# Row-max kernel: an explicit step plan, a new split of loads and shared rows, and results and last-row pieces moved into the ring tile

A Trainium2 kernel in Tile, reviewed for correctness before it was run.

## The reference

~~~python
import numpy as np
def setup_inputs():
    batch, seq, dim = 32, 512, 1024
    return {
        "x": np.random.randn(batch, seq, dim).astype(np.float32),
    }
def reference(x: np.ndarray) -> np.ndarray:
    return np.max(x, axis=-1).astype(np.float32)
import numpy as _np_drawn
_drawn = setup_inputs
def setup_inputs():
    _np_drawn.random.seed(38369560)
    return _drawn()
~~~

## The kernel before

This version passed the check below.

~~~python
from contextlib import ExitStack
import concourse.bass as bass
import concourse.tile as tile
from concourse import bass_isa, bass_utils, mybir
from concourse._compat import with_exitstack
F32 = mybir.dt.float32
BLOCKS = [
    [15, 15, 15, 14, 12, 11, 9, 8, 7, 6],
    [4, 3, 2, 2, 1, 1, 1],
]
RING = 46
SHARED = {7: (2, 3), 9: (4, 4), 11: (3, 3), 13: (2, 3), 16: (1, 1)}
TENSOR = [
    ("turn", 7, 0), ("back", 7, 0), ("turn", 9, 0), ("turn", 9, 1),
    ("back", 9, 0), ("turn", 11, 0), ("turn", 11, 1), ("back", 9, 1),
    ("turn", 13, 0), ("back", 11, 0), ("back", 11, 1), ("turn", 16, 0),
    ("back", 13, 0), ("back", 16, 0),
]
MERGE = {8: (7,), 12: (9,), 15: (11,), 18: (13, 16)}
NOSYNC = mybir.DependencyInfo(mybir.DependencyClass.NoSync, mybir.DependencyReason.DATA)
SYNC = mybir.DependencyInfo(mybir.DependencyClass.Sync, mybir.DependencyReason.DATA)
@with_exitstack
def kernel_body(
    ctx: ExitStack,
    tc: tile.TileContext,
    x: bass.AP,
    out: bass.AP,
):
    nc = tc.nc
    P = 128
    X = mybir.AxisListType.X
    ALU = mybir.AluOpType
    xf = x.flatten_outer_dims()
    N, D = xf.shape
    H = D // 2
    C = D // P
    I = N // P
    of = out.flatten_outer_dims()
    once = ctx.enter_context(tc.tile_pool(name="once", bufs=1))
    turned = ctx.enter_context(tc.tile_pool(name="turned", bufs=2))
    allr = ctx.enter_context(tc.tile_pool(name="allr", bufs=2))
    psum = ctx.enter_context(tc.tile_pool(name="psum", bufs=2, space=bass.MemoryType.PSUM))
    psmall = ctx.enter_context(tc.tile_pool(name="psmall", bufs=4, space=bass.MemoryType.PSUM))
    ring = once.tile([P, RING, D], F32)
    W = 336
    K = W - 1
    AT = I + 16
    MID = AT + K + W + 17
    res = once.tile([P, MID + D - W], F32)
    latest = {}
    def in_turn(engine, inst):
        if engine in latest:
            tc.add_manual_dep(inst.ins, latest[engine].ins.name, NOSYNC, reason="in turn")
        latest[engine] = inst
        return inst
    ident = once.tile([P, P], F32)
    colno = once.tile([P, P], F32)
    rowno = once.tile([P, 32], F32)
    in_turn("DVE", nc.vector.memset(ident, 1.0))
    in_turn("DVE", nc.vector.memset(rowno, 0.0))
    in_turn("DVE", nc.vector.tensor_tensor_scan(
        out=colno, data0=ident, data1=ident, initial=-1.0, op0=ALU.add, op1=ALU.mult))
    in_turn("DVE", nc.vector.transpose(out=rowno, in_=colno[:, :32]))
    for q in range(1, P // 32):
        part = rowno[q * 32:(q + 1) * 32, 0:1]
        in_turn("DVE", nc.vector.tensor_scalar(
            out=part, in0=part, scalar1=float(q * 32), scalar2=None, op0=ALU.add))
    in_turn("DVE", nc.vector.tensor_scalar(
        out=ident, in0=colno, scalar1=rowno[:, 0:1], scalar2=None, op0=ALU.is_equal))
    loads = []
    first = at = 0
    views = []
    for sizes in BLOCKS:
        S = sum(sizes) + 2 * (sizes is BLOCKS[-1])
        xb = xf[first * P:(first + S) * P, :].rearrange("(p i) d -> p i d", p=P)
        dst = bass.AP(tensor=of.tensor, offset=of.offset + first * P, ap=[[S, P], [1, S]])
        views.append((dst, res[:, first:first + S]))
        b = 0
        for n in sizes:
            if at + n > RING:
                at = 0
            loads.append((at, n, xb[:, b:b + n, :], first + b))
            at += n
            b += n
        first += S
    assert first == I
    def chunks(j):
        m, parts = SHARED[j]
        per = max(1, C // parts)
        return [(r, min(per, m - r)) for r in range(0, m, per)]
    def rows(j):
        start, n, _, _ = loads[j]
        return ring[:, start:start + n, :]
    tops = {}
    backs = {}
    def turn(j, c):
        m, parts = SHARED[j]
        r, q = chunks(j)[c]
        W = q * parts * P
        ps = psum.tile([P, D], F32)
        for i in range(q):
            for c0 in range(parts):
                k = i * parts + c0
                in_turn("PE", nc.tensor.transpose(
                    out=ps[:, k * P:(k + 1) * P],
                    in_=rows(j)[:, loads[j][1] - m + r + i, c0 * P:(c0 + 1) * P],
                    identity=ident,
                ))
        sb = turned.tile([P, D], F32)
        in_turn("ACT", nc.scalar.copy(out=sb[:, :W], in_=ps[:, :W]))
        top = allr.tile([P, D], F32)
        in_turn("POOL", nc.gpsimd.partition_all_reduce(
            top[:, :W], sb[:, :W], P, bass_isa.ReduceOp.max))
        tops[j, c] = top
    def share(j):
        m, parts = SHARED[j]
        if j not in backs:
            fetched = psmall.tile([P, parts + (parts < C), m], F32)
            backs[j] = fetched
        return backs[j]
    def back(j, c):
        m, parts = SHARED[j]
        r, q = chunks(j)[c]
        for i in range(q):
            for c0 in range(parts):
                k = i * parts + c0
                in_turn("PE", nc.tensor.transpose(
                    out=share(j)[:, c0, r + i:r + i + 1],
                    in_=tops[j, c][0:1, k * P:(k + 1) * P],
                    identity=ident[0:1, 0:1],
                ))
    def maximum(out, in_):
        return in_turn("DVE", nc.vector.reduce_max(out=out, in_=in_, axis=X))
    def merge(j):
        for i in MERGE.get(j, ()):
            _, k, _, c0 = loads[i]
            q, _ = SHARED[i]
            maximum(res[:, c0 + k - q:c0 + k], share(i).rearrange("p k m -> p m k"))
    issued = done = 0
    todo = list(TENSOR)
    for j in range(len(loads)):
        while issued < len(loads) and issued < j + 3:
            start, n, src, _ = loads[issued]
            held = any(s < start + n and start < s + k for s, k, _, _ in loads[j:issued])
            if held:
                break
            nc.sync.dma_start(out=rows(issued), in_=src)
            issued += 1
        while todo and todo[0][1] < (j if todo[0][0] == "back" else issued):
            what, i, c = todo.pop(0)
            (turn if what == "turn" else back)(i, c)
        _, n, _, col = loads[j]
        m, parts = SHARED.get(j, (0, 0))
        if n > m:
            maximum(res[:, col:col + n - m], rows(j)[:, :n - m, :])
        if m and parts < C:
            maximum(share(j)[:, parts, :], rows(j)[:, n - m:, parts * P:])
        merge(j)
    for what, i, c in todo:
        assert what == "back"
        back(i, c)
    if at + 1 > RING:
        at = 0
    piece = ring[:, at, :D - K]
    nc.sync.dma_start(out=piece, in_=xb[:, S - 2, :D - K])
    pair = xb[:, S - 2:, :].rearrange("p i d -> p (i d)")
    nc.sync.dma_start(out=res[:, AT:AT + K + W], in_=pair[:, D - K:D + W])
    nc.sync.dma_start(out=res[:, MID:], in_=pair[:, D + W:])
    latest_row = maximum(res[:, AT - 1:AT], piece)
    merge(len(loads))
    maximum(
        bass.AP(tensor=res.tensor, offset=res.offset + I - 2,
                ap=[list(res.ap[0]), [MID - 1 - (I - 2), 2]]),
        res[:, AT - 1:AT + K + W].rearrange("p (r k) -> p r k", r=2))
    merge(len(loads) + 1)
    maximum(res[:, I - 1:I], res[:, MID - 1:])
    for p, q in ((0, 48), (48, 96), (96, P)):
        store = nc.scalar.dma_start(out=views[0][0][p:q], in_=views[0][1][p:q])
        tc.add_manual_dep(store.ins, latest_row.ins.name, SYNC, reason="behind the loads")
    nc.scalar.dma_start(out=views[1][0], in_=views[1][1])
_INS = ['x']
_OUTS = [((32, 512), 'float32')]
def kernel(**inputs):
    import numpy as _np
    import concourse.bacc as _bacc
    import concourse.tile as _tile
    from concourse import mybir as _mybir
    from concourse.bass_utils import run_bass_kernel_spmd as _run
    nc = _bacc.Bacc("TRN2", target_bir_lowering=False, num_devices=1)
    arrays, args = {}, []
    for name in _INS:
        a = _np.ascontiguousarray(inputs[name])
        if a.dtype.kind in "iu":
            a = a.astype(_np.int64)
        arrays[f"in_{name}_dram"] = a
        args.append(nc.dram_tensor(f"in_{name}_dram", a.shape, _mybir.dt.from_np(a.dtype), kind="ExternalInput").ap())
    for i, (shape, dtype) in enumerate(_OUTS):
        dt = _mybir.dt.from_np(_np.dtype(dtype))
        args.append(nc.dram_tensor(f"out_{i}_dram", shape, dt, kind="ExternalOutput").ap())
    with _tile.TileContext(nc) as tc:
        kernel_body(tc, *args)
    r = _run(nc, [arrays], core_ids=[0])
    got = tuple(r.results[0][f"out_{i}_dram"] for i in range(len(_OUTS)))
    return got[0]
~~~

## The change

The kernel takes the maximum of each 1024-wide row. VectorE does most rows, and TensorE, ScalarE and GpSimd take some 128-column chunks of later rows through transpose, partition all-reduce and transpose back. The new version replaces the window and merge tables with one `PLAN` listing every direct, partial, turn, back, merge and final step, and issues a load once all planned readers of the ring rows it overwrites have been emitted. The results now live in the first `I` columns of the ring tile. The last two rows arrive as four pieces placed so that each second half is reduced together with the maximum of the first.

~~~diff
--- before.py
+++ after.py
@@ -4,20 +4,18 @@
 from concourse import bass_isa, bass_utils, mybir
 from concourse._compat import with_exitstack
 F32 = mybir.dt.float32
 BLOCKS = [
-    [15, 15, 15, 14, 12, 11, 9, 8, 7, 6],
+    [16, 15, 15, 13, 12, 11, 9, 8, 7, 6],
     [4, 3, 2, 2, 1, 1, 1],
 ]
-RING = 46
-SHARED = {7: (2, 3), 9: (4, 4), 11: (3, 3), 13: (2, 3), 16: (1, 1)}
-TENSOR = [
-    ("turn", 7, 0), ("back", 7, 0), ("turn", 9, 0), ("turn", 9, 1),
-    ("back", 9, 0), ("turn", 11, 0), ("turn", 11, 1), ("back", 9, 1),
-    ("turn", 13, 0), ("back", 11, 0), ("back", 11, 1), ("turn", 16, 0),
-    ("back", 13, 0), ("back", 16, 0),
-]
-MERGE = {8: (7,), 12: (9,), 15: (11,), 18: (13, 16)}
+RING = 47
+SHARED = {8: (2, 5), 9: (3, 2), 10: (4, 2), 11: (1, 8), 13: (2, 1), 14: (1, 4), 16: (1, 2)}
+PIECES = [(576, 448), (516, 508)]
+PLAN = """
+    d0 d1 d2 d3 d4 d5 d6 d7 t0 d8 t1 b0 p8 b1 m8 t2 d9 p9 t3 p10 b2 t4 m9 d11 b3 d12 m10 p13
+    t5 t6 p14 b4 d15 b5 m11 m13 p16 t7 f0 b6 f1 f2 b7 m14 f3 m16
+""".split()
 NOSYNC = mybir.DependencyInfo(mybir.DependencyClass.NoSync, mybir.DependencyReason.DATA)
 SYNC = mybir.DependencyInfo(mybir.DependencyClass.Sync, mybir.DependencyReason.DATA)
 @with_exitstack
 def kernel_body(
@@ -31,29 +29,26 @@
     X = mybir.AxisListType.X
     ALU = mybir.AluOpType
     xf = x.flatten_outer_dims()
     N, D = xf.shape
-    H = D // 2
     C = D // P
     I = N // P
     of = out.flatten_outer_dims()
     once = ctx.enter_context(tc.tile_pool(name="once", bufs=1))
     turned = ctx.enter_context(tc.tile_pool(name="turned", bufs=2))
     allr = ctx.enter_context(tc.tile_pool(name="allr", bufs=2))
     psum = ctx.enter_context(tc.tile_pool(name="psum", bufs=2, space=bass.MemoryType.PSUM))
     psmall = ctx.enter_context(tc.tile_pool(name="psmall", bufs=4, space=bass.MemoryType.PSUM))
-    ring = once.tile([P, RING, D], F32)
-    W = 336
-    K = W - 1
-    AT = I + 16
-    MID = AT + K + W + 17
-    res = once.tile([P, MID + D - W], F32)
+    ring = once.tile([P, I + RING * D], F32)
+    res = ring[:, :I]
     latest = {}
     def in_turn(engine, inst):
         if engine in latest:
             tc.add_manual_dep(inst.ins, latest[engine].ins.name, NOSYNC, reason="in turn")
         latest[engine] = inst
         return inst
+    def maximum(out, in_):
+        return in_turn("DVE", nc.vector.reduce_max(out=out, in_=in_, axis=X))
     ident = once.tile([P, P], F32)
     colno = once.tile([P, P], F32)
     rowno = once.tile([P, 32], F32)
     in_turn("DVE", nc.vector.memset(ident, 1.0))
@@ -64,15 +59,16 @@
     for q in range(1, P // 32):
         part = rowno[q * 32:(q + 1) * 32, 0:1]
         in_turn("DVE", nc.vector.tensor_scalar(
             out=part, in0=part, scalar1=float(q * 32), scalar2=None, op0=ALU.add))
-    in_turn("DVE", nc.vector.tensor_scalar(
+    identity = in_turn("DVE", nc.vector.tensor_scalar(
         out=ident, in0=colno, scalar1=rowno[:, 0:1], scalar2=None, op0=ALU.is_equal))
     loads = []
+    views = []
+    last = len(PIECES)
     first = at = 0
-    views = []
     for sizes in BLOCKS:
-        S = sum(sizes) + 2 * (sizes is BLOCKS[-1])
+        S = sum(sizes) + last * (sizes is BLOCKS[-1])
         xb = xf[first * P:(first + S) * P, :].rearrange("(p i) d -> p i d", p=P)
         dst = bass.AP(tensor=of.tensor, offset=of.offset + first * P, ap=[[S, P], [1, S]])
         views.append((dst, res[:, first:first + S]))
         b = 0
@@ -83,101 +79,123 @@
             at += n
             b += n
         first += S
     assert first == I
-    def chunks(j):
-        m, parts = SHARED[j]
+    shared = [SHARED.get(j, (0, C)) for j in range(len(loads))]
+    chunks = []
+    for j, (m, parts) in enumerate(shared):
         per = max(1, C // parts)
-        return [(r, min(per, m - r)) for r in range(0, m, per)]
+        chunks += [(j, r, min(per, m - r)) for r in range(0, m, per)]
     def rows(j):
         start, n, _, _ = loads[j]
-        return ring[:, start:start + n, :]
+        return ring[:, I + start * D:I + (start + n) * D].rearrange("p (i d) -> p i d", d=D)
     tops = {}
-    backs = {}
-    def turn(j, c):
-        m, parts = SHARED[j]
-        r, q = chunks(j)[c]
+    fetched = {}
+    def share(j):
+        m, parts = shared[j]
+        if j not in fetched:
+            got = psmall.tile([P, parts + (parts < C), m], F32)
+            fetched[j] = got
+        return fetched[j]
+    def turn(k):
+        j, r, q = chunks[k]
+        m, parts = shared[j]
         W = q * parts * P
         ps = psum.tile([P, D], F32)
         for i in range(q):
-            for c0 in range(parts):
-                k = i * parts + c0
+            for c in range(parts):
+                w = (i * parts + c) * P
                 in_turn("PE", nc.tensor.transpose(
-                    out=ps[:, k * P:(k + 1) * P],
-                    in_=rows(j)[:, loads[j][1] - m + r + i, c0 * P:(c0 + 1) * P],
+                    out=ps[:, w:w + P],
+                    in_=rows(j)[:, loads[j][1] - m + r + i, c * P:(c + 1) * P],
                     identity=ident,
                 ))
         sb = turned.tile([P, D], F32)
         in_turn("ACT", nc.scalar.copy(out=sb[:, :W], in_=ps[:, :W]))
         top = allr.tile([P, D], F32)
         in_turn("POOL", nc.gpsimd.partition_all_reduce(
             top[:, :W], sb[:, :W], P, bass_isa.ReduceOp.max))
-        tops[j, c] = top
-    def share(j):
-        m, parts = SHARED[j]
-        if j not in backs:
-            fetched = psmall.tile([P, parts + (parts < C), m], F32)
-            backs[j] = fetched
-        return backs[j]
-    def back(j, c):
-        m, parts = SHARED[j]
-        r, q = chunks(j)[c]
+        tops[k] = top
+    def back(k):
+        j, r, q = chunks[k]
+        parts = shared[j][1]
         for i in range(q):
-            for c0 in range(parts):
-                k = i * parts + c0
+            for c in range(parts):
+                w = (i * parts + c) * P
                 in_turn("PE", nc.tensor.transpose(
-                    out=share(j)[:, c0, r + i:r + i + 1],
-                    in_=tops[j, c][0:1, k * P:(k + 1) * P],
+                    out=share(j)[:, c, r + i:r + i + 1],
+                    in_=tops[k][0:1, w:w + P],
                     identity=ident[0:1, 0:1],
                 ))
-    def maximum(out, in_):
-        return in_turn("DVE", nc.vector.reduce_max(out=out, in_=in_, axis=X))
+    def direct(j):
+        _, n, _, col = loads[j]
+        k = n - shared[j][0]
+        maximum(res[:, col:col + k], rows(j)[:, :k, :])
+    def partial(j):
+        m, parts = shared[j]
+        maximum(share(j)[:, parts, :], rows(j)[:, loads[j][1] - m:, parts * P:])
     def merge(j):
-        for i in MERGE.get(j, ()):
-            _, k, _, c0 = loads[i]
-            q, _ = SHARED[i]
-            maximum(res[:, c0 + k - q:c0 + k], share(i).rearrange("p k m -> p m k"))
-    issued = done = 0
-    todo = list(TENSOR)
-    for j in range(len(loads)):
-        while issued < len(loads) and issued < j + 3:
+        _, n, _, col = loads[j]
+        maximum(res[:, col + n - shared[j][0]:col + n], share(j).rearrange("p k m -> p m k"))
+    at = at if at + 3 <= RING else 0
+    pieces = []
+    tail = []
+    room = I + at * D
+    for r, widths in enumerate(PIECES):
+        c = 0
+        for q, w in enumerate(widths):
+            room = -(-(room + 1) // 16) * 16
+            pieces.append((ring[:, room:room + w], xb[:, S - last + r, c:c + w]))
+            if tail and q:
+                tail[-1] = (ring[:, room - 1:room], tail[-1][1])
+            tail.append((res[:, I - last + r:I - last + r + 1],
+                         ring[:, room - (q > 0):room + w]))
+            room += w
+            c += w
+        assert c == D
+    assert room <= I + (at + 3) * D
+    readers = [0] * len(loads)
+    for step in PLAN:
+        if step[0] in "dp":
+            readers[int(step[1:])] += 1
+        elif step[0] == "t":
+            readers[chunks[int(step[1:])][0]] += 1
+    issued = 0
+    behind = None
+    def issue():
+        nonlocal issued
+        while issued < len(loads):
             start, n, src, _ = loads[issued]
-            held = any(s < start + n and start < s + k for s, k, _, _ in loads[j:issued])
-            if held:
-                break
-            nc.sync.dma_start(out=rows(issued), in_=src)
+            if any(readers[j] and s < start + n and start < s + k
+                   for j, (s, k, _, _) in enumerate(loads[:issued])):
+                return
+            load = nc.sync.dma_start(out=rows(issued), in_=src)
             issued += 1
-        while todo and todo[0][1] < (j if todo[0][0] == "back" else issued):
-            what, i, c = todo.pop(0)
-            (turn if what == "turn" else back)(i, c)
-        _, n, _, col = loads[j]
-        m, parts = SHARED.get(j, (0, 0))
-        if n > m:
-            maximum(res[:, col:col + n - m], rows(j)[:, :n - m, :])
-        if m and parts < C:
-            maximum(share(j)[:, parts, :], rows(j)[:, n - m:, parts * P:])
-        merge(j)
-    for what, i, c in todo:
-        assert what == "back"
-        back(i, c)
-    if at + 1 > RING:
-        at = 0
-    piece = ring[:, at, :D - K]
-    nc.sync.dma_start(out=piece, in_=xb[:, S - 2, :D - K])
-    pair = xb[:, S - 2:, :].rearrange("p i d -> p (i d)")
-    nc.sync.dma_start(out=res[:, AT:AT + K + W], in_=pair[:, D - K:D + W])
-    nc.sync.dma_start(out=res[:, MID:], in_=pair[:, D + W:])
-    latest_row = maximum(res[:, AT - 1:AT], piece)
-    merge(len(loads))
-    maximum(
-        bass.AP(tensor=res.tensor, offset=res.offset + I - 2,
-                ap=[list(res.ap[0]), [MID - 1 - (I - 2), 2]]),
-        res[:, AT - 1:AT + K + W].rearrange("p (r k) -> p r k", r=2))
-    merge(len(loads) + 1)
-    maximum(res[:, I - 1:I], res[:, MID - 1:])
+        if any(readers[j] and s < at + 3 and at < s + k for j, (s, k, _, _) in enumerate(loads)):
+            return
+        while pieces:
+            nc.sync.dma_start(out=pieces[0][0], in_=pieces[0][1])
+            pieces.pop(0)
+    for step in PLAN:
+        issue()
+        kind, k = step[0], int(step[1:])
+        if kind in "dp":
+            (direct if kind == "d" else partial)(k)
+            readers[k] -= 1
+        elif kind == "t":
+            turn(k)
+            readers[chunks[k][0]] -= 1
+        elif kind == "b":
+            back(k)
+        elif kind == "m":
+            merge(k)
+        else:
+            inst = maximum(*tail[k])
+            if behind is None:
+                behind = inst
     for p, q in ((0, 48), (48, 96), (96, P)):
         store = nc.scalar.dma_start(out=views[0][0][p:q], in_=views[0][1][p:q])
-        tc.add_manual_dep(store.ins, latest_row.ins.name, SYNC, reason="behind the loads")
+        tc.add_manual_dep(store.ins, behind.ins.name, SYNC, reason="behind the loads")
     nc.scalar.dma_start(out=views[1][0], in_=views[1][1])
 _INS = ['x']
 _OUTS = [((32, 512), 'float32')]
 def kernel(**inputs):
~~~

## The check

The check is the build for the chip, then a run in the instruction-level simulator with its race detector on. The run must end, and the outputs must be finite and agree with the reference within bounds. The ways it can end:

A. it passes
B. a data race: two accesses to the same memory (SBUF, PSUM or DRAM) that nothing orders, a PSUM bank conflict among them
C. a semaphore race: a wait that different increments can meet, or an increment or clear that is not ordered with a wait and can change what the wait sees
D. deadlock or hang: instructions wait on each other for ever, whether the build finds the cycle, the simulator stops, or the run times out
E. NaN or inf turns up in an output or on the way
F. wrong values: finite, but they differ from the reference by more than the check allows
G. a read of memory that was never written or still holds another tile's data, or an access out of bounds
H. the build refuses the kernel: no space, an operand or instruction that the hardware rules do not allow, or a check of the builder such as low-precision accumulation
I. the chip stops the program with an error

## The review, before the run

**Ring reuse (least trusted).** Starts and lengths come out as j0 (0,16), j1 (16,15), j2 (31,15), j3 (0,13), j4 (13,12), j5 (25,11), j6 (36,9), j7 (0,8), j8 (8,7), j9 (15,6), j10 (21,4), j11 (25,3), j12 (28,2), j13 (30,2), j14 to j16 one row each at 32, 33 and 34. `at` ends at 35.

`issue()` stops while `readers[j] and s < start + n and start < s + k`. Stepping it:
- Before d0: loads 0–2. Before d1: 3. Before d2: 4.
- Before d3: 5 and 6. Before d4: 7. Before d5: 8–10.
- Before d6: 11–16. Before d7: the four pieces, since rows 35–37 are clear once d6 is emitted.

Every reader follows its load in program order, and every overwriting load follows the old readers. Tile therefore sees true RAW and WAR pairs. Rows read by TensorE (loads 8 and later) are never overwritten.

**Plan coverage.** Chunks number k0,k1 = load 8, k2 = 9, k3 = 10, k4 = 11, k5 = 13, k6 = 14, k7 = 16, which agrees with t0–t7 and b0–b7. Loads 10, 13, 14 and 16 have no direct rows (m = n), and the plan has no d10, d13, d14 or d16. Load 11 has eight parts and no partial. All seven merges are present. Result columns 0–127 are each produced.

**Tail pieces.** Columns are 35984–36560, 36576–37024, 37040–37556 and 37568–38076. f0 writes 36575 and f1 reads 36575–37024. f2 writes 37567 and f3 reads 37567–38076. The helper columns lie in gaps that no piece writes, and no unwritten gap column is read. The end, 38076, is below 128 + 38·1024 = 39040. The old kernel also had a NOSYNC link beside an adjacent VectorE RAW, and passed.

**PSUM.** `ps` takes 2 slots × 2 banks and `got` takes 4 × 1, eight banks in all. First writes of the seven shares come in the order 8, 9, 10, 13, 14, 11, 16. m8, m9 and m10 precede p14, b4 and p16, so at most three shares are live in four slots. b0, p8, b1 and m8 alternate TensorE and VectorE in one bank, and Tile orders same-bank pairs within a tensor. The Trainium skill's PSUM page says `first_mm` clears bits and not data, so p8's values survive b1. Every share element is written before its merge.

**Deadlock.** TensorE order is t0 t1 b0 b1 t2 t3 b2 t4 b3 t5 t6 b4 b5 t7 b6 b7. The second `top` buffer makes GpSimd's t6 wait for b4, which follows t6's transposes. Those transposes need only the ScalarE copy of t4, so there is no cycle. The old list had the same shape (`("turn", 11, 1)` before `("back", 9, 1)`). VectorE merges wait only on backs that do not depend on later VectorE steps.

**Space.** The ring tile is (128 + 47·1024)·4 = 193024 bytes. The old `ring` plus `res` took 188416 + 6080 = 194496, so the build needs less than before.

**Shapes.** The widths W are 640, 640, 768, 1024, 1024, 256, 512 and 256, all within D. No 128-column transpose crosses a bank. `rows(j)` gives the same `[P, n, D]` as before.

**Stores.** The first three read columns 0–111 and also wait for f0 through `behind`. The last reads 112–127, after f1, f3 and the merges. The DRAM destinations are disjoint.

**Load 0.** It now has 16·1024·4 = 65536 bytes contiguous per partition, where 61440 was the maximum before. The skill's DMA page treats only rows longer than 64 KiB as needing a cut, so this should build. It is the one operand size that is new at a limit.

**Numerics.** Maxima, copies and fp32 transposes are the operations used before.

Chances: A 0.88, B 0.02, C 0.01, D 0.03, E 0.005, F 0.015, G 0.01, H 0.025, I 0.005.

Forecast: A

## The result

The version passed the check. It also gave the right result on a Trainium2 chip.

## Which parts matter

Each of these was run through the same check:

- the change without its part at lines 35 to 35 (from `H = D // 2`) of the kernel before: passed the check

## Why

**Ring reuse.** A load is emitted only when no planned reader of an earlier load remains on the ring rows it covers: `if any(readers[j] and s < start + n and start < s + k`. `readers` counts every `d`, `p` and `t` step of `PLAN`, and each count drops only after its step is emitted.

Load 3 covers ring rows 0–12, where load 0 lay, so it appears after d0. Loads 8–10 appear after d4, and loads 11–16 after d5. The four pieces cover rows 35–37, last held by load 5 (row 35) and load 6 (rows 36 and 37), so they appear after d6. Every step finds its own load already emitted. Tile therefore sees each old read before the new write, and each new write before its own reads.

A test that let load 3 out before d0 would probably show no race. Tile takes the code's order as the wanted one, so d0 would read load 3's rows as its first thirteen: wrong values. Not run.

**Two-part rows.** `room = -(-(room + 1) // 16) * 16` leaves at least one column in front of each piece. f0 writes column 36575 and f1 reads 36575–37023. f2 writes 37567 and f3 reads 37567–38075. No f step reads the rest of a gap.

Tile sees the read after write on that one column, and f0 also stands before f1 in the VectorE chain. Had `room - (q > 0)` been plain `room`, f1 would reduce only the last 448 of 1024 columns and many results in that column would be too small. Not run.

**Shares in PSUM.** `ps` takes four banks and the shares take four. First writes come in the order 8, 9, 10, 13, 14, 11, 16. The fifth, sixth and seventh need freed slots; m8, m9 and m10 free three, and all three merges stand earlier in `PLAN`.

In share 8, b0, p8 and b1 fill separate elements of one bank and m8 reads them all. The kernel before also mixed transposes and a VectorE reduction in one share and passed. A merge moved in front of its last back would read elements that were never written. Not run.

**`top` buffers.** Two slots serve eight chunks, so t6's all-reduce on GpSimd reuses t4's slot. In code order t6 comes first and b4, the last reader of that slot, comes later. The all-reduce of t6 waits for b4. b4 stands behind t6's transposes on TensorE, but those write `ps` and need nothing from b4: besides load 14 and earlier TensorE work they need a `ps` slot, which t4's ScalarE copy frees. No cycle closes. The earlier table had the same shape, with `("turn", 11, 1)` ahead of `("back", 9, 1)`.

**Coverage and space.** `BLOCKS` sums to 112 and 14, and the two last rows make 128. Each result column is written by one `d`, `m`, f1 or f3 step. The merged ring tile takes 193024 bytes per partition, against 194496 for the two tiles it replaces.

**What the runs settle.** The whole version passed the check and gave the right result on a chip. The version that kept `H = D // 2` also passed. `H` is used nowhere, so that run adds nothing about ring, plan or pieces. No run removed a guard or moved a plan step, so the slips above rest on reading alone. Nothing shown settles whether the new split is faster.

## On a chip

The chip result shown is right, which covers what the simulator left open for the run or runs behind it. One place where a chip could differ is f0 followed at once by f1 on VectorE: the Trainium skill's VectorE page says that two VectorE instructions in order do not by themselves make a read after write safe, so f1 has to wait for f0's write and not merely follow it. Tile tracks that read after write; the wait it emits is not shown. How many chip runs were made is not shown.

## The review in hindsight

The forecast was right. Two steps decided it: stepping `issue()` through the plan with the real ring starts, and listing the piece columns so that 36575 and 37567 could be seen to lie in gaps. Walking the TensorE order against the `top` slots then closed the deadlock question.

One sentence is loose. "The second `top` buffer makes GpSimd's t6 wait for b4" reads as if one particular buffer were meant. The wait exists because there are only two, so t6 takes the slot that t4 held. Its sequel, "Those transposes need only the ScalarE copy of t4", also leaves out load 14 and the earlier TensorE work. Both precede t6 in the code, so the conclusion stands.

The 65536-byte row of load 0, named as new at a limit, built and ran.

## What to carry to other kernels

When a hand-written plan decides when ring rows are loaded again, compute every start and length and step the plan once, checking that each overwriting load is emitted after the last old reader and before its own first reader. Where a tile framework orders accesses by code order, a slip there can give wrong values without a race report. When a helper column is squeezed between pieces, write out the column ranges, and check that it lies in a gap and that its reader waits for the write to it. A passing run with an unused line restored adds nothing about the rest of the change.
